# A change to a kernel

A Trainium2 kernel in Tile. Each change is traced through the code before it is run; then its result is given, and at the end why.

## The inputs

From the reference program:

~~~python
D_MODEL = 1024
BATCH = 1
SEQ = 512
DEPTH = 2
D_FF = 2816
EPS = 1e-6
FOURIER_GROUPS = 8
FOURIER_GROUP_DIM = 128
FOURIER_WIDTH = FOURIER_GROUPS * FOURIER_GROUP_DIM
DIL_PAIRS = ((128, 1), (512, 4), (2048, 16))
DIL_HEADS_PER_GROUP = 2
DIL_HEAD_DIM = 64
DIL_HEADS = DIL_HEADS_PER_GROUP * len(DIL_PAIRS)
DIL_WIDTH = DIL_HEADS * DIL_HEAD_DIM
DIL_OUT_WIDTH = DIL_HEADS_PER_GROUP * DIL_HEAD_DIM
DIFF_HEADS = 4
DIFF_HEAD_DIM = 64
DIFF_QK_WIDTH = DIFF_HEADS * 2 * DIFF_HEAD_DIM
DIFF_V_DIM = 2 * DIFF_HEAD_DIM
DIFF_V_WIDTH = DIFF_HEADS * DIFF_V_DIM
SUBLN_EPS = 1e-5
Q_BLOCK = 128
IN_WIDTH = FOURIER_WIDTH + 3 * DIL_WIDTH + 2 * DIFF_QK_WIDTH + DIFF_V_WIDTH
N_BRANCHES = 3
NUM_BUCKETS = 32
MAX_DISTANCE = 1024
N_BIAS_HEADS = DIL_HEADS + DIFF_HEADS
NEG_INF = -1e30
kernel_name = "hybrid_gated_fourier_dilated_diff_encoder"
_drawn_inputs = setup_inputs
def setup_inputs(seed: int = 0) -> dict:
    key = jax.random.key(seed)
    ks = jax.random.split(key, 26)
    def nrm(k, shape, fan_in):
        return jax.random.normal(k, shape, jnp.float32) * (fan_in ** -0.5)
    def gain(k, shape):
        return 1.0 + 0.05 * jax.random.normal(k, shape, jnp.float32)
    L = DEPTH
    return {
        "x": jax.random.normal(ks[0], (BATCH, SEQ, D_MODEL), jnp.float32),
        "g_ffn1": gain(ks[1], (L, D_MODEL)),
        "w_ffn1_gate": nrm(ks[2], (L, D_MODEL, D_FF), D_MODEL),
        "w_ffn1_up": nrm(ks[3], (L, D_MODEL, D_FF), D_MODEL),
        "w_ffn1_down": nrm(ks[4], (L, D_FF, D_MODEL), D_FF),
        "g_mix": gain(ks[5], (L, D_MODEL)),
        "w_in": nrm(ks[6], (L, D_MODEL, IN_WIDTH), D_MODEL),
        "w_gate": nrm(ks[7], (L, D_MODEL, N_BRANCHES * D_MODEL), D_MODEL),
        "b_gate": 0.02 * jax.random.normal(ks[8], (L, N_BRANCHES * D_MODEL), jnp.float32),
        "w_br_a": nrm(ks[9], (L, FOURIER_WIDTH, D_MODEL), FOURIER_WIDTH),
        "w_br_b": nrm(ks[10], (L, DIL_OUT_WIDTH, D_MODEL), DIL_OUT_WIDTH),
        "w_br_c": nrm(ks[11], (L, DIFF_V_WIDTH, D_MODEL), DIFF_V_WIDTH),
        "w_out": nrm(ks[12], (L, D_MODEL, D_MODEL), D_MODEL),
        "lam_q1": 0.1 * jax.random.normal(ks[13], (L, DIFF_HEAD_DIM), jnp.float32),
        "lam_k1": 0.1 * jax.random.normal(ks[14], (L, DIFF_HEAD_DIM), jnp.float32),
        "lam_q2": 0.1 * jax.random.normal(ks[15], (L, DIFF_HEAD_DIM), jnp.float32),
        "lam_k2": 0.1 * jax.random.normal(ks[16], (L, DIFF_HEAD_DIM), jnp.float32),
        "subln_g": gain(ks[17], (L, DIFF_V_DIM)),
        "rel_bias": 0.5 * jax.random.normal(ks[18], (NUM_BUCKETS, N_BIAS_HEADS), jnp.float32),
        "g_ffn2": gain(ks[19], (L, D_MODEL)),
        "w_ffn2_gate": nrm(ks[20], (L, D_MODEL, D_FF), D_MODEL),
        "w_ffn2_up": nrm(ks[21], (L, D_MODEL, D_FF), D_MODEL),
        "w_ffn2_down": nrm(ks[22], (L, D_FF, D_MODEL), D_FF),
        "g_final": gain(ks[23], (D_MODEL,)),
    }
def setup_inputs(seed=0):
    import zlib
    import numpy as np
    out = dict(_drawn_inputs(seed))
    spreads = {}
    factors = {'b_gate': 8.0, 'lam_q1': 3.32, 'lam_k1': 2.879, 'lam_q2': 3.246, 'lam_k2': 3.84}
    for name, (base, spread) in spreads.items():
        noise = np.random.default_rng([zlib.crc32(name.encode()), seed]).standard_normal(out[name].shape)
        drawn = base * np.exp(spread * noise) if base else spread * noise
        out[name] = __import__('jax').numpy.asarray(drawn.astype(out[name].dtype))
    for name, factor in factors.items():
        out[name] = (out[name] * factor).astype(out[name].dtype)
    return out
~~~

## The kernel

This version passes the check below. Parts that the changes do not touch are left out, as marked.

~~~python
import math
from collections import deque
from contextlib import ExitStack
import numpy as np
import concourse.bass as bass
import concourse.tile as tile
from concourse import mybir
from concourse._compat import with_exitstack
F32 = mybir.dt.float32
F32R = mybir.dt.float32r
AF = mybir.ActivationFunctionType
ALU = mybir.AluOpType
P = 128
S = 512
D = 1024
KD = D // P
DFF = 2816
NF = DFF // P
DEPTH = 2
NTB = S // P
EPS = 1e-6
SUBLN_EPS = 1e-5
NDIL = 2
NDIFF = 4
UNITS_IN_FLIGHT = 4
GATES_AHEAD = 4
HEAD_US = 6.0
BUCKETS = 32
MAXDIST = 1024
NEG = -1e30
FGROUPS = ((0, 8), (8, 16), (16, 22))
OH_DIFF, OH_D1, OH_D4, OH_D16, OH_N = 0, 1024, 2048, 2304, 2560
def _bucket(rel):
    half = BUCKETS // 2
    exact = half // 2
    n = np.abs(rel)
    nf = np.maximum(n, 1).astype(np.float32)
    large = exact + (
        np.log(nf / np.float32(exact)) / np.float32(math.log(MAXDIST / exact)) * np.float32(half - exact)
    ).astype(np.int32)
    large = np.minimum(large, half - 1)
    return np.where(rel > 0, half, 0) + np.where(n < exact, n, large)
def _onehot():
    oh = np.zeros((BUCKETS + 1, OH_N), np.float32)
    def put(col, rel, valid):
        if valid:
            oh[int(_bucket(np.array(rel))), col] = 1.0
        else:
            oh[BUCKETS, col] = 1.0
# ... lines 50 to 71 left out
class Estimate:
    def __init__(self):
        self.time = self.ready = 0.0
    def pe(self, us):
        self.time += us
        self.ready = self.time + 0.1
    def engine(self, raw, fixed, each):
        return _Engine(self, raw, fixed, each)
class _Engine:
    def __init__(self, est, raw, fixed, each):
        self.est, self.raw, self.fixed, self.each, self.free = est, raw, fixed, each, 0.0
    def __getattr__(self, name):
        call = getattr(self.raw, name)
        def issue(out, *args, **kwargs):
            n = 1
            for d in out.shape[1:]:
                n *= d
            self.free = max(self.free, self.est.ready) + self.fixed + n * self.each
            self.est.ready = self.free + 0.1
            return call(out, *args, **kwargs)
        return issue
@with_exitstack
def encoder_kernel(ctx: ExitStack, tc: tile.TileContext, I: dict, out: bass.AP):
    nc = tc.nc
    T = nc.tensor
    cpool = ctx.enter_context(tc.tile_pool(name="consts", bufs=1))
    xpool = ctx.enter_context(tc.tile_pool(name="x", bufs=1))
    pairs = ctx.enter_context(tc.tile_pool(name="pairs", bufs=21))
    xspool = ctx.enter_context(tc.tile_pool(name="xs", bufs=KD))
    wpool = ctx.enter_context(tc.tile_pool(name="w", bufs=3))
    tpool = ctx.enter_context(tc.tile_pool(name="t", bufs=6))
    npool = ctx.enter_context(tc.tile_pool(name="n", bufs=1))
    spool = ctx.enter_context(tc.tile_pool(name="s", bufs=4))
    psum = ctx.enter_context(tc.tile_pool(name="ps", bufs=8, space=bass.MemoryType.PSUM))
    dram = ctx.enter_context(tc.tile_pool(name="dr", bufs=1, space=bass.MemoryType.DRAM))
    est = Estimate()
    V, A = est.engine(nc.vector, 0.07, 1.04e-3), est.engine(nc.scalar, 0.2, 0.83e-3)
    G = est.engine(nc.gpsimd, 0.2, 2.4e-3)
    uid = [0]
    def nm(s):
        uid[0] += 1
        return f"{s}{uid[0]}"
    def pair(dtype=F32R, shape=(2, 512)):
        return pairs.tile([P, *shape], dtype, tag="pair", name=nm("pr"))
    def xpair():
        return xspool.tile([P, 2, 512], F32R, tag="xs", name=nm("xs"))
    def tmp():
        return tpool.tile([P, 512], F32, tag="t", name=nm("t"))
    def tma():
        return tpool.tile([P, 512], F32, tag="ta", name=nm("ta"), bufs=8)
    def acc():
        return psum.tile([P, 512], F32, tag="acc", name=nm("acc"))
    def small(n, tag):
        return spool.tile([P, n], F32, tag=tag, name=nm(tag))
    def f(ap):
        return ap.bitcast(F32)
    def split(hi, lo, src):
        A.activation(hi, src, AF.Copy)
        V.tensor_tensor(lo, src, f(hi), op=ALU.subtract)
    def beside(*args, **kwargs):
        t = est.ready
        A.activation(*args, **kwargs)
        est.ready = t
    def splits(parts, at):
        ready = []
        for (hi, lo, src), t in zip(parts, at):
            est.ready = t
            A.activation(hi, src, AF.Copy)
            ready.append(est.ready)
        for (hi, lo, src), t in zip(parts, ready):
            est.ready = t
            V.tensor_tensor(lo, src, f(hi), op=ALU.subtract)
    def mm(ps, w, xx, start, stop, us):
        T.matmul(ps, w, xx, start=start, stop=stop)
        est.pe(us)
    def mm3(ps, w, xx, start, stop, us=0.228):
        mm(ps, w[1], xx[0], start, False, us)
        mm(ps, w[0], xx[1], False, False, us)
        mm(ps, w[0], xx[0], False, stop, us)
    class Op:
        def __init__(self, src, nb, body, sums=False):
            self.src, self.nb, self.body, self.sums = src, nb, body, sums
            self.w, self.done, self.at = None, False, 0.0
        def parts(self, n):
            return [wpool.tile([P, 896], F32R, tag=t, name=nm(t), bufs=4)[:, :n] for t in ("whi", "wlo")]
        def raw(self):
            return wpool.tile([P, 1024], F32, tag="raw", name=nm("raw"), bufs=4)
# ... lines 159 to 195 left out
        def weights(self):
            if self.w is None:
                deque(self.load(), 0)
            return self.w
# ... lines 200 to 202 left out
    later = deque()
    def push(src, nb, body, sums=False):
        op = Op(src, nb, body, sums)
        ops.append(op)
        return op
    def spawn(gen, at=0.0):
        c = [at, gen]
        chains.append(c)
        return c
    def advance(c):
        est.ready = c[0]
        try:
            wait = next(c[1])
            c[0] = est.ready + wait
        except StopIteration:
            chains.remove(c)
# ... lines 219 to 235 left out
    def step():
        ready = [c for c in chains if c[0] <= est.time]
        if ready:
            advance(min(ready, key=lambda c: c[0]))
        elif not fill():
            est.time = min(c[0] for c in chains)
    def until(op):
        while not op.done:
            step()
    def drain():
        while ops or running[0]:
            step()
    def finish(c):
        while c in chains:
            advance(c)
    def run(gens, inflight, at=0.0):
        gens = deque(gens)
        active = []
        while gens or active:
            active = [c for c in active if c in chains]
            if gens and len(active) < inflight:
                active.append(spawn(gens.popleft(), max(at, est.time)))
            elif active:
                step()
    def wk(w, k, n=P):
        per = w[0][0].shape[1] // n
        i, k = divmod(k, per)
        return w[i][0][:, k * n:(k + 1) * n], w[i][1][:, k * n:(k + 1) * n]
    def hl(p):
        return p[:, 0], p[:, 1]
    def project(ps, w, xs, k0=0, first=True, last=True):
        for k in range(len(xs)):
            mm3(ps, wk(w, k0 + k), xs[k], first and k == 0, last and k == len(xs) - 1)
            yield
    def seven(te, to, share):
        sh, sl, a = pair(), pair(), pair()
# ... lines 272 to 276 left out
        sh, sl, a = (t.rearrange("p a (b c) -> p (a b) c", b=2) for t in (sh, sl, a))
# ... lines 278 to 291 left out
        return ((a[:, 0], a[:, 3]), (a[:, 1], b[:, 0]), (a[:, 2], b[:, 1]),
                *((sh[:, i], sl[:, i]) for i in range(4)))
    SEVEN = ((0, 0), (5, 5), (4, 3), (3, 4), (2, 6), (6, 2), (1, 1))
    def sevenfold(po, w, xs, first, last):
        for m, (ww, xx) in enumerate(zip(w, xs)):
            for i, (wi, xi) in enumerate(SEVEN):
                mm3(po[i // 2][:, i % 2 * 256:i % 2 * 256 + 256], (ww[0][:, wi], ww[1][:, wi]), xx[xi],
                    first and m == 0 and i % 2 == 0, last and m == len(xs) - 1 and (i % 2 == 1 or i == 6), 0.12)
                if i % 2:
                    yield
    vecs = cpool.tile([P, I["vecs"].shape[1]], F32, name="vecs")
    nc.sync.dma_start(vecs, I["vecs"])
    x = xpool.tile([P, KD, S], F32, name="x")
    ident = cpool.tile([P, P], F32, name="ident")
    ones = cpool.tile([P, 1], F32, name="ones")
    V.memset(ones, 1.0)
    ones_r = cpool.tile([P, P], F32R, name="ones_r")
    V.tensor_copy(ones_r, ones.to_broadcast([P, P]))
    mhalf = cpool.tile([P, 4], F32, name="mhalf")
    V.memset(mhalf, -0.5)
    halfb = cpool.tile([P, DEPTH * 24], F32, name="halfb")
    cosf = cpool.tile([P, P], F32, name="cosf")
    VEC_G, VEC_B, VEC_SUB = 0, (3 * DEPTH + 1) * KD, (3 * DEPTH + 1) * KD + DEPTH * 24
    def gain(i, k):
        return vecs[:, VEC_G + i * KD + k:VEC_G + i * KD + k + 1]
    def rstd_cols(sq, scale, eps, tag):
        ss = acc()
        for c in range(NTB):
            mm(ss[:, c:c + 1], sq[:, c * P:(c + 1) * P], ones, True, True, 0.21)
        return rstd(ss, NTB, scale, eps, tag)
    def rstd(ss, n, scale, eps, tag):
        v = small(4, tag + "v")
        V.tensor_scalar(v[:, :n], ss[:, :n], scale, eps, op0=ALU.mult, op1=ALU.add)
        r = small(4, tag + "r")
        G.tensor_tensor(r[:, :n], v[:, :n], mhalf[:, :n], op=ALU.pow)
        return r[:, :n]
    def diagonals(cols):
        n = cols.shape[1]
        ch = spool.tile([P, 4], F32R, tag="ch", name=nm("ch"))
        cl = small(4, "cl")
        split(ch[:, :n], cl[:, :n], cols)
        dg = pair()
        for i, c in enumerate((f(ch), cl)):
            V.tensor_tensor(dg[:, i, :n * P].rearrange("p (c q) -> p c q", c=n),
                            ident.unsqueeze(1).to_broadcast([P, n, P]),
                            c[:, :n].unsqueeze(2).to_broadcast([P, n, P]), op=ALU.mult)
        return dg
    def bcast(dg, n=NTB):
        ps = acc()
        mm(ps[:, :n * P], ones_r, dg[:, 1, :n * P], True, False, 0.054 * n)
        mm(ps[:, :n * P], ones_r, dg[:, 0, :n * P], False, True, 0.054 * n)
        return ps
    class Norm:
        def __init__(self, i):
            self.i, self.xs = i, [None] * KD
            self.n = 0
            self.chain = self.rows = None
            self.late = deque()
        def pairs(self, k):
            p = xpair()
            beside(p[:, 0], x[:, k, :], AF.Copy, scale=gain(self.i, k))
            V.scalar_tensor_tensor(p[:, 1], x[:, k, :], gain(self.i, k), f(p[:, 0]),
                                   op0=ALU.mult, op1=ALU.subtract)
            self.xs[k] = hl(p)
        def square(self, k):
            if self.n == 0:
                self.sum = npool.tile([P, 512], F32, tag="sum", name=nm("sum"))
                beside(self.sum, x[:, k, :], AF.Square)
            else:
                sq = tmp()
                beside(sq, x[:, k, :], AF.Square)
                V.tensor_add(self.sum, self.sum, sq)
            self.n += 1
            if self.n == KD:
                self.chain = spawn(self.stats(), min(est.ready, est.time + 6.0))
        def stats(self):
            self.cols = rstd_cols(self.sum, 1.0 / D, EPS, "nr")
            yield 2.0
            dg = diagonals(self.cols)
            yield 2.0
            ps = bcast(dg)
            self.rows = npool.tile([P, 512], F32, tag="rows", name=nm("rows"))
            A.activation(self.rows, ps, AF.Copy)
        def block(self, k):
            self.pairs(k)
            self.square(k)
        def ready(self):
            finish(self.chain)
        def flush(self):
            while self.late:
                self.late.popleft()()
        def then(self, act):
            def wait():
                while self.rows is None:
                    yield 0.2
                self.flush()
            if self.rows is not None and not self.late:
                act()
                return
            self.late.append(act)
            if len(self.late) == 1:
                spawn(wait(), est.time)
# ... lines 394 to 396 left out
    class LastNorm:
        def __init__(self):
            self.sum = [None, None]
        def block(self, k, half):
            cs = slice(half * 256, half * 256 + 256)
            sq = tmp()
            A.activation(sq[:, :256], x[:, k, cs], AF.Square)
            A.activation(x[:, k, cs], x[:, k, cs], AF.Copy, scale=gain(3 * DEPTH, k))
            if k == 0:
                self.sum[half] = npool.tile([P, 256], F32, tag="sum", name=nm("sum"))
                V.tensor_copy(self.sum[half], sq[:, :256])
            elif k < KD - 1:
                V.tensor_add(self.sum[half], self.sum[half], sq[:, :256])
            else:
                spawn(self.finish(half, (self.sum[half], sq)), est.ready)
        def finish(self, half, parts):
            ss = acc()
            for c in range(2):
                for i, sq in enumerate(parts):
                    mm(ss[:, c:c + 1], sq[:, c * P:(c + 1) * P], ones, i == 0, i == 1, 0.21)
            dg = diagonals(rstd(ss, 2, 1.0 / D, EPS, "nr"))
            yield 1.2
# ... lines 419 to 424 left out
    def ffn(l, which, norm, nxt):
        wg, wu, wd = (I[f"w_ffn{which}_{n}"][l] for n in ("gate", "up", "down"))
        wq = I[f"w_ffn{which}_quad"][l]
        hs = [None] * NF
        forms = [j < FGROUPS[-1][0] for j in range(NF)]
        share = []
        def tile_ops(j):
            pg = []
            def gate(w):
                pg.append(acc())
                yield from project(pg[0], w, norm.xs)
            def up(w):
                pu = acc()
                yield from project(pu, w, norm.xs)
                def act():
# ... lines 440 to 445 left out
                    V.tensor_mul(b, b, c)
                    if not forms[j]:
                        h = pair()
                        split(h[:, 0], h[:, 1], b)
                        hs[j] = hl(h)
                    else:
                        hs[j] = b
                        e = j - j % 2
                        if any(j in g[:1] for g in FGROUPS):
                            share.clear()
                        if hs[e] is not None and hs[e + 1] is not None:
                            hs[e] = seven(hs[e], hs[e + 1], share)
                norm.then(act)
            push(wg[j], KD, gate)
            push(wu[j], KD, up)
        def down_ops(o, f0, f1, half=None):
            po = []
            cs = slice(0, 512) if half is None else slice(half * 256, half * 256 + 256)
            us = 0.228 if half is None else 0.12
            def part(a0, a1):
                def body(w):
                    if a0 == f0:
                        po.append(acc())
                    for k in range(a0, a1):
                        mm3(po[0][:, cs], wk(w, k - a0), [t[:, cs] for t in hs[k]], k == f0, k == f1 - 1, us)
                        yield
                    if a1 == f1:
                        V.scalar_tensor_tensor(x[:, o, cs], po[0][:, cs], 0.5, x[:, o, cs],
                                               op0=ALU.mult, op1=ALU.add)
                        if half is not None:
                            nxt.block(o, half)
                        elif f1 == NF:
# ... lines 478 to 480 left out
        def quad_ops(o, f0, f1):
            po = []
            def part(a0, a1):
                def body(w):
                    if a0 == f0:
                        po.extend(acc() for _ in range(4))
                    yield from sevenfold(po, w, [hs[k] for k in range(a0, a1, 2)], a0 == f0, a1 == f1)
                    if a1 == f1:
                        later.append(lambda: combine(po, o))
                push(wq[o // 2][:, a0 * 256:a1 * 256], 2 * (a1 - a0), body, True)
            for a0 in range(f0, f1, 4):
                part(a0, min(a0 + 4, f1))
        def combine(po, o):
            p1, p6, p7, p5, p3, p4, p2 = (po[i // 2][:, i % 2 * 256:i % 2 * 256 + 256] for i in range(7))
            h1, vu, c2, c1 = tmp()[:, :256], tmp(), tmp(), tmp()
            v, u = vu[:, :256], vu[:, 256:]
            A.activation(h1, p1, AF.Copy, scale=0.5)
            V.scalar_tensor_tensor(v, p6, 0.5, h1, op0=ALU.mult, op1=ALU.subtract)
            V.scalar_tensor_tensor(u, p7, 0.5, v, op0=ALU.mult, op1=ALU.add)
            V.scalar_tensor_tensor(c2.rearrange("p (t c) -> p t c", t=2),
                                   p5.unsqueeze(1).to_broadcast([P, 2, 256]), 0.5,
                                   vu.rearrange("p (t c) -> p t c", t=2), op0=ALU.mult, op1=ALU.add)
            V.scalar_tensor_tensor(c2[:, :256], p3, 0.5, c2[:, :256], op0=ALU.mult, op1=ALU.add)
            V.tensor_add(x[:, o + 1, :], x[:, o + 1, :], c2)
            V.scalar_tensor_tensor(c1[:, 256:], p4, 0.5, u, op0=ALU.mult, op1=ALU.subtract)
            V.scalar_tensor_tensor(c1[:, :256], p2, 0.5, h1, op0=ALU.mult, op1=ALU.add)
            V.tensor_add(x[:, o, :], x[:, o, :], c1)
        downs = deque()
        for f0, f1 in FGROUPS:
# ... lines 510 to 513 left out
            if forms[f0]:
                downs.extend((o, f0, f1) for o in range(0, KD, 2))
        for half in (0, 1) if isinstance(nxt, LastNorm) else (None,):
            for o in range(KD):
                down_ops(o, f0, f1, half)
    skewed = []
    def bias_tables():
        rel = cpool.tile([BUCKETS + 1, 10], F32, name="rel")
        V.memset(rel[BUCKETS:BUCKETS + 1, :], NEG)
        nc.sync.dma_start(rel[:BUCKETS, :], I["rel_bias"])
        vecd = dram.tile([10, OH_N], F32, name="vecd")
        for c in range(OH_N // 512):
            oh = tma()
            nc.sync.dma_start(oh[:BUCKETS + 1, :], I["c_onehot"][:, c * 512:(c + 1) * 512])
            yield 6.0
            ps = acc()
            mm(ps[:10, :], rel, oh[:BUCKETS + 1, :], True, True, 0.86)
            tb = tma()
            V.tensor_copy(tb[:10, :], ps[:10, :])
            nc.sync.dma_start(vecd[:, c * 512:(c + 1) * 512], tb[:10, :])
        for head in range(10):
            c0, n, step_, pitch = (
                (OH_D1, 1023, 4, 1536), (OH_D4, 255, 1, 384), (OH_D16, 255, 1, 384)
            )[head // 2] if head < 6 else (OH_DIFF, 1023, 1, 1152)
            sk = dram.tile([P, pitch], F32, name=f"skew{head}")
            nc.sync.dma_start(
                bass.AP(tensor=sk.tensor, offset=sk.offset, ap=[[pitch + step_, P], [1, n]]),
                bass.AP(tensor=vecd.tensor, offset=vecd.offset + head * OH_N + c0, ap=[[0, P], [1, n]]))
            skewed.append(sk)
            yield 3.0
    def toeplitz(dst, head, base, n):
        nc.sync.dma_start(dst, skewed[head][:, base:base + n])
    def token_major(l, norm, name, n, evict):
        ps = []
        def body(kk):
            def go(w):
                if kk == 0:
                    ps.extend(acc() for _ in range(NTB))
                for tb in range(NTB):
                    for k2 in range(2):
                        k = 2 * kk + k2
                        xx = tuple(t[:, tb * P:(tb + 1) * P] for t in norm.xs[k])
                        ww = wk(w, k2, n)
                        mm3(ps[tb][:, :n], xx, ww, k == 0, k == KD - 1, 0.228 * n / 512)
                        yield
                if kk == KD // 2 - 1:
# ... lines 560 to 564 left out
        return op
    def feature_tile(l, norm, t, scale, use):
        def body(w):
            ps = acc()
            yield from project(ps, w, norm.xs)
            norm.ready()
            o = tmp()
            if scale is None:
                V.tensor_mul(o, ps, norm.rows)
            else:
                V.scalar_tensor_tensor(o, ps, scale, norm.rows, op0=ALU.mult, op1=ALU.mult)
            use(o)
        return push(I["w_in"][l][t], KD, body)
    HALF = (slice(0, 64), slice(64, 128))
    def stack_query(view, q2, src):
        for m in range(2):
            own, other = HALF[m], HALF[1 - m]
            A.activation(view(q2[own, m]), src[own], AF.Copy)
            V.tensor_tensor(view(q2[other, m]), src[own], view(f(q2[own, m])), op=ALU.subtract)
    kzs = deque()
    for i in range(2):
        kz = cpool.tile([P, 2, 512], F32R, name=f"kz{i}")
        for m in range(2):
            nc.gpsimd.memset(f(kz[HALF[1 - m], m]), 0.0)
        kzs.append(kz)
    def stack_key(src):
        kz = kzs[0]
        kzs.rotate(1)
        k2 = pair()
        for m in range(2):
            own, other = HALF[m], HALF[1 - m]
            A.activation(kz[own, m], src[own], AF.Copy)
            V.tensor_tensor(k2[own, m], src[own], f(kz[own, m]), op=ALU.subtract)
            A.activation(k2[other, m], src[own], AF.Copy)
        return kz, k2
    def stacked(ps, q2, cols, key, m):
        kz, k2 = key
        mm(ps, q2[:, m, cols], k2[:, m], True, False, 0.228)
        mm(ps, q2[:, m, cols], kz[:, m], False, True, 0.228)
    def by4(ap):
        return ap.rearrange("p (u r) -> p r u", r=4)
    def fourier_tables():
        chan = pair()
        raw = tma()
        nc.sync.dma_start(raw[:, :256], I["c_chan"])
        split(chan[:, 0, :256], chan[:, 1, :256], raw[:, :256])
        pos = []
        for i in range(2):
            raw = tma()
            nc.sync.dma_start(raw, I["c_pos"][i])
            t = pair()
            split(t[:, 0], t[:, 1], raw)
            pos.append(t)
        return chan, pos
    def fold(norm, eo):
        def evict(ps):
            for b in range(2):
                a0 = tma()
                A.activation(a0, ps[b], AF.Copy, scale=norm.cols[:, b:b + 1])
                for par in range(2):
                    t = tma()
                    V.scalar_tensor_tensor(t, ps[b + 2], norm.cols[:, b + 2:b + 3], a0, op0=ALU.mult,
                                           op1=(ALU.add, ALU.subtract)[par])
                    p = pair()
                    split(p[:, 0], p[:, 1], t)
                    eo[par].append(p)
        return evict
    def fourier_group(g, eo, chan, pos, ya):
        gs = slice(g % 4 * P, (g % 4 + 1) * P)
        z = acc()
        z4 = z.rearrange("p (h n) -> p h n", h=4)
        for par in range(2):
            for b in range(2):
                bs = slice(b * 256, (b + 1) * 256)
                e = eo[par][b]
                mm3(z4[:, par:4:2, :], (e[:, 0, gs], e[:, 1, gs]),
                    (pos[par][:, 0, bs], pos[par][:, 1, bs]), b == 0, b == 1, 0.108)
        zp = pair()
        split(zp[:, 0], zp[:, 1], z)
        zn = small(1, "zn")
        V.tensor_copy(zn, z[:, 256:257])
        yield 0.1
        pq = acc()
        for i in range(2):
            hs = slice(i * 256, (i + 1) * 256)
            cs = slice(i * P, (i + 1) * P)
            mm3(pq[:, hs], (chan[:, 0, cs], chan[:, 1, cs]), (zp[:, 0, hs], zp[:, 1, hs]), True, True, 0.108)
        mm(pq[:, 256:257], cosf, zn, True, True, 0.21)
        q = tma()
        A.activation(q[:, :256], pq[:, 256:], AF.Copy)
        y = tma()
        V.tensor_tensor(y[:, :256].rearrange("p (j r) -> p r j", r=2),
                        pq[:, :256].rearrange("p (r j) -> p r j", r=2),
                        q[:, :256].rearrange("p (r j) -> p r j", r=2), op=ALU.subtract)
        V.tensor_tensor(y[:, 510:256:-2], pq[:, 1:128], q[:, 1:128], op=ALU.add)
        V.tensor_tensor(y[:, 511:256:-2], pq[:, 128:256], q[:, 128:256], op=ALU.add)
        V.tensor_copy(y[:, 0:1], pq[:, 0:1])
        V.tensor_copy(y[:, 256:257], q[:, 0:1])
# ... lines 663 to 665 left out
    def dilated_inputs(l, norm):
        d = {}
        def values(ps):
            v0 = pair(F32, (NTB, P))
            vt = pair(F32, (NTB, 256))
            for tb in range(NTB):
                r = norm.cols[:, tb:tb + 1]
                A.activation(v0[:, tb, :], ps[tb][:, :P], AF.Copy, scale=r)
                A.activation(vt[:, tb, :], ps[tb][:, P:384], AF.Copy, scale=r)
            vd = dram.tile([S, 256], F32, name=nm("vd"))
            nc.sync.dma_start(vd.rearrange("(t p) c -> p t c", p=P), vt)
            v12 = pair(F32, (4, 2, 2, 64))
            nc.sync.dma_start(v12, vd.rearrange("(u r) (g s c) -> u r g s c", r=4, g=2, s=2))
            d["v0"], d["v12"] = v0, v12
        def query(g):
            def use(q):
                if g == 0:
                    q0 = d["q0"] = pair()
                    stack_query(lambda ap: ap.rearrange("p (r u) -> p r u", r=4), q0, by4(q))
                else:
                    if g == 1:
                        d["q12"] = pair(F32)
                    A.activation(d["q12"][:, g - 1].rearrange("p (r u) -> p r u", r=4), by4(q), AF.Copy)
            return use
        def key(g):
            def use(k):
                if g == 0:
                    d["k0"] = stack_key(k)
                else:
                    if g == 1:
                        d["k12"] = pair(F32)
                    A.activation(d["k12"][:, g - 1].rearrange("p (r u) -> p r u", r=4), by4(k), AF.Copy)
            return use
        def push_values():
            token_major(l, norm, "w_vb", 384, values)
        def push_qk():
            for g in range(3):
                feature_tile(l, norm, g, 0.125, query(g))
                op = feature_tile(l, norm, 3 + g, None, key(g))
            return op
        return d, push_values, push_qk
    def dilated_bias(s):
        b0 = pair(F32, (1024,))
        toeplitz(b0[:, :515], s, 508, 515)
        toeplitz(b0[:, 516:644], 2 + s, 127, P)
        toeplitz(b0[:, 644:772], 4 + s, 127, P)
        return b0
    def dilated_unit(d, po, s, r, bias):
        q0, k0, q12, k12, v0, v12 = (d[n] for n in ("q0", "k0", "q12", "k12", "v0", "v12"))
        sl = slice(s * 64, s * 64 + 64)
        rs = slice(r * P, (r + 1) * P)
        if s not in bias:
            bias[s] = dilated_bias(s)
        b0 = bias[s]
        la, lb = acc(), acc()
        stacked(la, q0, rs, k0, s)
        for g in range(2):
            mm(lb[:, g * P:(g + 1) * P], q12[sl, g, rs], k12[sl, g, rs], True, True, 0.216)
        ta, tb_ = tma(), tma()
        m1, m2 = small(1, "m1"), small(1, "m2")
        V.tensor_tensor_reduce(ta, la, b0[:, 3 - r:515 - r], -1.0, 3e38, ALU.add, ALU.min, m1)
        V.tensor_tensor_reduce(tb_[:, :256], lb[:, :256], b0[:, 516:772], -1.0, m1, ALU.add, ALU.min, m2)
        s2 = small(2, "s2")
        A.activation(ta, ta, AF.Exp, bias=m2, scale=-1.0, accum_out=s2[:, 0:1])
        A.activation(tb_[:, :256], tb_[:, :256], AF.Exp, bias=m2, scale=-1.0, accum_out=s2[:, 1:2])
        yield 0.1
        z = small(1, "z")
        V.tensor_add(z, s2[:, 0:1], s2[:, 1:2])
        V.reciprocal(z, z)
        V.tensor_scalar(ta, ta, z, None, op0=ALU.mult)
        V.tensor_scalar(tb_[:, :256], tb_[:, :256], z, None, op0=ALU.mult)
        yield 0.1
        qa, qb_ = acc(), acc()
        for c in range(4):
            T.transpose(qa[:, c * P:(c + 1) * P], ta[:, c * P:(c + 1) * P], ident)
            est.pe(0.109)
        for g in range(2):
            T.transpose(qb_[:, g * P:(g + 1) * P], tb_[:, g * P:(g + 1) * P], ident)
            est.pe(0.109)
        pa, pb = tma(), tma()
        A.activation(pa, qa, AF.Copy)
        V.tensor_copy(pb[:, :256], qb_[:, :256])
        yield 0.1
        for c in range(4):
            mm(po[sl, rs], v0[:, c, sl], pa[:, c * P:(c + 1) * P], c == 0, False, 0.108)
        for g in range(2):
            mm(po[sl, rs], v12[:, r, g, s, :], pb[:, g * P:(g + 1) * P], False, g == 1, 0.108)
    def diff_inputs(l, norm):
        lam_init = 0.8 - 0.6 * math.exp(-0.3 * l)
        d = {"vc": [], "y": [None] * NDIFF}
        lq = tma()
        nc.sync.dma_start(lq[:, :256], bass.AP(tensor=I["lam"].tensor, offset=I["lam"].offset + l * 256,
                                               ap=[[0, P], [1, 256]]))
        e2 = small(2, "e2")
        lt = tma()
        for i in range(2):
            V.tensor_tensor_reduce(lt[:, :64], lq[:, 128 * i:128 * i + 64], lq[:, 128 * i + 64:128 * i + 128],
                                   1.0, 0.0, ALU.mult, ALU.add, e2[:, i:i + 1])
        A.activation(e2, e2, AF.Exp)
        nlam = d["nlam"] = small(1, "nlam")
        V.scalar_tensor_tensor(nlam, e2[:, 1:2], -lam_init, e2[:, 0:1], op0=ALU.add, op1=ALU.subtract)
        gs = d["gs"] = small(1, "gs")
        V.tensor_scalar(gs, vecs[:, VEC_SUB + l:VEC_SUB + l + 1], 1.0 - lam_init, None, op0=ALU.mult)
        def values(ps):
            for tb in range(NTB):
                r = norm.cols[:, tb:tb + 1]
                t = pair()
                A.activation(t[:, 0], ps[tb], AF.Copy, scale=r)
                V.scalar_tensor_tensor(t[:, 1], ps[tb], r, f(t[:, 0]), op0=ALU.mult, op1=ALU.subtract)
                d["vc"].append(t)
        token_major(l, norm, "w_vc", 512, values)
        return d
    def diff_qk(l, norm, d, h):
        def keep(name):
            def use(t):
                if name == "q":
                    d["bias", h] = pair(F32, (1024,))
                    toeplitz(d["bias", h][:, :896], 6 + h, 127, 896)
                    d[name, h] = pair()
                    stack_query(lambda ap: ap, d[name, h], t)
                else:
                    d[name, h] = stack_key(t)
            return use
        feature_tile(l, norm, 6 + h, 0.125, keep("q"))
        return feature_tile(l, norm, 10 + h, None, keep("k"))
    def diff_unit(d, h, b, hd):
        while not d["qk", h].done:
            yield 0.2
        est.ready = max(est.ready, d["qk", h].at)
        yield 0.0
        if "po" not in hd:
            hd["po"] = acc()
        bias, po, qp, kp = d["bias", h], hd["po"], d["q", h], d["k", h]
        bb, b2 = b // 2, b % 2
        bs = slice(b * P, (b + 1) * P)
        es = []
        z = small(2, "z2")
        for m in range(2):
            lg = acc()
            stacked(lg, qp, bs, kp, m)
            e = tma()
            mx = small(1, "mx")
            V.tensor_tensor_reduce(e, lg, bias[:, 384 - b * P:896 - b * P], -1.0, 3e38, ALU.add, ALU.min, mx)
            A.activation(e, e, AF.Exp, bias=mx, scale=-1.0, accum_out=z[:, m:m + 1])
            es.append(e)
        yield 0.1
        V.reciprocal(z, z)
        V.tensor_mul(z[:, 1:2], z[:, 1:2], d["nlam"])
        V.tensor_scalar(es[0], es[0], z[:, 0:1], None, op0=ALU.mult)
        V.scalar_tensor_tensor(es[0], es[1], z[:, 1:2], es[0], op0=ALU.mult, op1=ALU.add)
        yield 0.1
        if b2 == 0:
            hd["a", bb] = pair(F32R, (NTB, 256)), pair(F32R, (NTB, 256))
        ah, al = hd["a", bb]
        tr = acc()
        for c in range(NTB):
            T.transpose(tr[:, c * P:(c + 1) * P], es[0][:, c * P:(c + 1) * P], ident)
            est.pe(0.216)
        dst = slice(b2 * P, (b2 + 1) * P)
        tr3 = tr.rearrange("p (c q) -> p c q", c=NTB)
        A.activation(ah[:, :, dst], tr3, AF.Copy)
        V.tensor_tensor(al[:, :, dst], tr3, f(ah[:, :, dst]), op=ALU.subtract)
        hd["done"] = hd.get("done", 0) + 1
# ... lines 829 to 833 left out
        for c in range(NTB):
            hs = slice(h * P, (h + 1) * P)
            mm3(po[:, bb * 256:(bb + 1) * 256], (d["vc"][c][:, 0, hs], d["vc"][c][:, 1, hs]),
                (ah[:, c, :], al[:, c, :]), c == 0, c == NTB - 1, 0.108)
        if bb == 1:
            d["ln", h] = spawn(diff_norm(d, h, po), est.ready)
    def diff_norm(d, h, po):
        sq = tma()
        A.activation(sq, po, AF.Square)
        yield 0.1
        cols = rstd_cols(sq, 1.0 / P, SUBLN_EPS, "sr")
# ... lines 845 to 847 left out
        rb = bcast(dg)
        rs = tma()
        A.activation(rs, rb, AF.Copy)
        o = tma()
        V.scalar_tensor_tensor(o, po, d["gs"], rs, op0=ALU.mult, op1=ALU.mult)
        y = pair()
        split(y[:, 0], y[:, 1], o)
        d["y"][h] = hl(y)
    def gate(l, norm, b, o, use):
        def body(w):
            ps = acc()
            yield from project(ps, w, norm.xs)
            norm.ready()
            t = tmp()
            V.tensor_mul(t, ps, norm.rows)
            c = l * 24 + b * KD + o
            A.activation(t, t, AF.Tanh, bias=halfb[:, c:c + 1], scale=0.5)
            use(t)
        return push(I["w_gate"][l][b * KD + o], KD, body)
    def branch(src, nb, ys, use):
        def body(w):
            ps = acc()
            yield from project(ps, w, ys())
            use(ps)
        return push(src, nb, body)
    def mix(l, norm, nxt):
        chan, pos = fourier_tables()
        eos = [([], []), ([], [])]
        ya = [None] * KD
        a0 = token_major(l, norm, "w_a0", 512, fold(norm, eos[0]))
        dd, push_values, push_qk = dilated_inputs(l, norm)
        push_values()
        until(a0)
        a1 = token_major(l, norm, "w_a1", 512, fold(norm, eos[1]))
        dqk = push_qk()
        def groups(half):
            run([fourier_group(4 * half + g, eos[half], chan, pos, ya) for g in range(4)], 2, est.ready)
        groups(0)
        until(a1)
        groups(1)
        until(dqk)
        m = [None] * KD
        ts = [{} for _ in range(3)]
        def gated(t, y, out):
            V.scalar_tensor_tensor(out, t, 1.0, y, op0=ALU.add, op1=ALU.mult)
        def hold(b, o):
            return lambda t: ts[b].__setitem__(o, t)
        def keep(o):
            def use(y):
                if o % 2 == 0:
                    p = pair(F32)
                    m[o], m[o + 1] = p[:, 0], p[:, 1]
                A.activation(m[o], y, AF.Copy)
            return use
        def add(o):
            def use(y):
                t = ts[1][o]
                gated(t, y, t)
                V.tensor_add(m[o], m[o], t)
            return use
        for o in range(KD):
            branch(I["w_br_a"][l][o], KD, lambda: ya, keep(o))
        c = diff_inputs(l, norm)
        c["qk", 0] = diff_qk(l, norm, c, 0)
        po = acc()
        bias = {}
        run([dilated_unit(dd, po, s, r, bias) for s in range(2) for r in range(4)], 2)
        yb = pair()
        A.activation(by4(yb[:, 0]), po.rearrange("p (r u) -> p r u", r=4), AF.Copy)
        V.tensor_tensor(by4(yb[:, 1]), po.rearrange("p (r u) -> p r u", r=4), by4(f(yb[:, 0])), op=ALU.subtract)
        until(c["qk", 0])
        o = 0
        for h in range(1, NDIFF + 1):
            if h < NDIFF:
                c["qk", h] = diff_qk(l, norm, c, h)
            for _ in range(2):
                gate(l, norm, 0, o, lambda t, o=o: gated(t, m[o], m[o]))
                gate(l, norm, 1, o, hold(1, o))
                branch(I["w_br_b"][l][o], 1, lambda: [hl(yb)], add(o))
                o += 1
        for o in range(GATES_AHEAD):
            gate(l, norm, 2, o, hold(2, o))
        hds = [{} for _ in range(NDIFF)]
        run([diff_unit(c, h, b, hds[h]) for h in range(NDIFF) for b in range(NTB)], UNITS_IN_FLIGHT)
        merged = [None] * KD
        def merge(o):
            def use(y):
                t = ts[2][o]
                gated(t, y, t)
                V.tensor_add(t, m[o], t)
                mp = pair()
                split(mp[:, 0], mp[:, 1], t)
                merged[o] = hl(mp)
            return use
        def heads():
            for h in range(NDIFF):
                finish(c["ln", h])
            return c["y"]
        for o in range(KD):
            if o + GATES_AHEAD < KD:
                gate(l, norm, 2, o + GATES_AHEAD, hold(2, o + GATES_AHEAD))
            branch(I["w_br_c"][l][o], 4, heads, merge(o))
        def out_op(o):
            def body(w):
                ps = acc()
                yield from project(ps, w, merged)
                V.scalar_tensor_tensor(x[:, o, :], ps, 0.5, x[:, o, :], op0=ALU.mult, op1=ALU.add)
                nxt.block(o)
            push(I["w_out"][l][o], KD, body)
        for o in range(KD):
            out_op(o)
    norm, nxt = Norm(0), Norm(1)
# ... lines 960 to 972 left out
    est.time = HEAD_US
    def squares():
        for k in range(KD):
            norm.square(k)
            yield 0.0
    spawn(squares(), est.time)
    nc.sync.dma_start(ident, I["c_ident"])
    nc.sync.dma_start(cosf, I["c_chan"][:, :P])
    V.tensor_scalar(halfb, vecs[:, VEC_B:VEC_B + DEPTH * 24], 0.5, None, op0=ALU.mult)
    tables = spawn(bias_tables(), 40.0)
    for l in range(DEPTH):
# ... lines 984 to 988 left out
        mix(l, norm, nxt)
        norm, nxt = nxt, Norm(3 * l + 3) if l + 1 < DEPTH else LastNorm()
        ffn(l, 2, norm, nxt)
        drain()
        norm, nxt = nxt, Norm(3 * l + 4) if l + 1 < DEPTH else None
    while chains:
        step()
def _tiles(w):
    L, K, N = w.shape
    return w.reshape(L, K // P, P, N // P, P).transpose(0, 3, 2, 1, 4).reshape(L, N // P, P, K)
def _quads(w):
    L, K, N = w.shape
    b = w.reshape(L, K // 256, 2, P, N // 256, 2, P).transpose(0, 4, 3, 1, 2, 5, 6)
    q = np.stack([b[..., 0, 1, :], b[..., 0, 0, :], b[..., 1, 0, :], b[..., 1, 1, :]], 4)
    return q.reshape(L, N // 256, P, 2 * K)
def _layout(i):
    L = DEPTH
# ... lines 1006 to 1022 left out
    for l in range(L):
        for n in ("g_ffn1", "g_mix", "g_ffn2"):
            cols.append(i[n][l].reshape(KD, P).T)
    cols.append(i["g_final"].reshape(KD, P).T)
    for l in range(L):
        cols.append(i["b_gate"][l].reshape(24, P).T)
    for l in range(L):
        cols.append(i["subln_g"][l].reshape(1, P).T)
    a["vecs"] = np.concatenate(cols, 1)
    a["lam"] = np.stack([i["lam_q1"], i["lam_k1"], i["lam_q2"], i["lam_k2"]], 1)
# ... lines 1033 to 1038 left out
def kernel(**inputs):
    import concourse.bacc as bacc
    from concourse.bass_utils import run_bass_kernel_spmd
    arrays = _layout({k: np.asarray(v) for k, v in inputs.items()})
    nc = bacc.Bacc("TRN2", target_bir_lowering=False, num_devices=1, dynamic_dma_scratch_size=1024)
    aps = {
        k: nc.dram_tensor(f"in_{k}", v.shape, mybir.dt.from_np(v.dtype), kind="ExternalInput").ap()
        for k, v in arrays.items()
    }
    out = nc.dram_tensor("out_0", (D, S), F32, kind="ExternalOutput").ap()
# ... lines 1049 to 1054 left out
~~~

## The check

Each version is built for the chip and then run in the instruction-level simulator with its race detector on. The run must end, and the outputs must be finite and agree with the reference within bounds. A version can fail by a data race, a semaphore race, a deadlock, NaN or inf, wrong values, a read of memory that it has not written, or a refusal by the build. The simulator fills memory that was never written with NaN and refuses most reads of bytes that still belong to an earlier tile. Tile gives a tile its slot at its first write; tiles of one tag take their slots in the order in which the code first writes them, while other ready work may be reordered; a deadlock over slots is found when the kernel is built.

## Change 1, to the kernel above

~~~diff
--- before.py
+++ after.py
@@ -710,46 +710,56 @@
         toeplitz(b0[:, 516:644], 2 + s, 127, P)
         toeplitz(b0[:, 644:772], 4 + s, 127, P)
         return b0
-    def dilated_unit(d, po, s, r, bias):
+    def dilated_unit(d, po, r, bias):
         q0, k0, q12, k12, v0, v12 = (d[n] for n in ("q0", "k0", "q12", "k12", "v0", "v12"))
-        sl = slice(s * 64, s * 64 + 64)
         rs = slice(r * P, (r + 1) * P)
-        if s not in bias:
-            bias[s] = dilated_bias(s)
-        b0 = bias[s]
-        la, lb = acc(), acc()
-        stacked(la, q0, rs, k0, s)
+        if not bias:
+            bias.extend(dilated_bias(s) for s in range(2))
+        la, lb = [acc(), acc()], acc()
+        for s in range(2):
+            stacked(la[s], q0, rs, k0, s)
         for g in range(2):
-            mm(lb[:, g * P:(g + 1) * P], q12[sl, g, rs], k12[sl, g, rs], True, True, 0.216)
-        ta, tb_ = tma(), tma()
-        m1, m2 = small(1, "m1"), small(1, "m2")
-        V.tensor_tensor_reduce(ta, la, b0[:, 3 - r:515 - r], -1.0, 3e38, ALU.add, ALU.min, m1)
-        V.tensor_tensor_reduce(tb_[:, :256], lb[:, :256], b0[:, 516:772], -1.0, m1, ALU.add, ALU.min, m2)
-        s2 = small(2, "s2")
-        A.activation(ta, ta, AF.Exp, bias=m2, scale=-1.0, accum_out=s2[:, 0:1])
-        A.activation(tb_[:, :256], tb_[:, :256], AF.Exp, bias=m2, scale=-1.0, accum_out=s2[:, 1:2])
+            for s in range(2):
+                mm(lb[:, s * 256 + g * P:s * 256 + (g + 1) * P], q12[HALF[s], g, rs], k12[HALF[s], g, rs],
+                   True, True, 0.216)
+        ta, tb = [tma(), tma()], tma()
+        z = small(2, "z")
+        for s in range(2):
+            bs = slice(s * 256, s * 256 + 256)
+            m1, m2 = small(1, "m1"), small(1, "m2")
+            V.tensor_tensor_reduce(ta[s], la[s], bias[s][:, 3 - r:515 - r], -1.0, 3e38, ALU.add, ALU.min, m1)
+            V.tensor_tensor_reduce(tb[:, bs], lb[:, bs], bias[s][:, 516:772], -1.0, m1, ALU.add, ALU.min, m2)
+            s2 = small(2, "s2")
+            A.activation(ta[s], ta[s], AF.Exp, bias=m2, scale=-1.0, accum_out=s2[:, 0:1])
+            A.activation(tb[:, bs], tb[:, bs], AF.Exp, bias=m2, scale=-1.0, accum_out=s2[:, 1:2])
+            V.tensor_add(z[:, s:s + 1], s2[:, 0:1], s2[:, 1:2])
         yield 0.1
-        z = small(1, "z")
-        V.tensor_add(z, s2[:, 0:1], s2[:, 1:2])
         V.reciprocal(z, z)
-        V.tensor_scalar(ta, ta, z, None, op0=ALU.mult)
-        V.tensor_scalar(tb_[:, :256], tb_[:, :256], z, None, op0=ALU.mult)
+        for s in range(2):
+            bs = slice(s * 256, s * 256 + 256)
+            V.tensor_scalar(ta[s], ta[s], z[:, s:s + 1], None, op0=ALU.mult)
+            V.tensor_scalar(tb[:, bs], tb[:, bs], z[:, s:s + 1], None, op0=ALU.mult)
         yield 0.1
-        qa, qb_ = acc(), acc()
-        for c in range(4):
-            T.transpose(qa[:, c * P:(c + 1) * P], ta[:, c * P:(c + 1) * P], ident)
-            est.pe(0.109)
-        for g in range(2):
-            T.transpose(qb_[:, g * P:(g + 1) * P], tb_[:, g * P:(g + 1) * P], ident)
-            est.pe(0.109)
-        pa, pb = tma(), tma()
-        A.activation(pa, qa, AF.Copy)
-        V.tensor_copy(pb[:, :256], qb_[:, :256])
+        pt = []
+        for i, t in enumerate((*ta, tb)):
+            q = acc()
+            for c in range(4):
+                T.transpose(q[:, c * P:(c + 1) * P], t[:, c * P:(c + 1) * P], ident)
+                est.pe(0.109)
+            p = tma()
+            if i == 2:
+                V.tensor_copy(p, q)
+            else:
+                A.activation(p, q, AF.Copy)
+            pt.append(p)
         yield 0.1
-        for c in range(4):
-            mm(po[sl, rs], v0[:, c, sl], pa[:, c * P:(c + 1) * P], c == 0, False, 0.108)
-        for g in range(2):
-            mm(po[sl, rs], v12[:, r, g, s, :], pb[:, g * P:(g + 1) * P], False, g == 1, 0.108)
+        for c in range(6):
+            for s in range(2):
+                if c < 4:
+                    v, p = v0[:, c, HALF[s]], pt[s][:, c * P:(c + 1) * P]
+                else:
+                    v, p = v12[:, r, c - 4, s, :], pt[2][:, s * 256 + (c - 4) * P:s * 256 + (c - 3) * P]
+                mm(po[HALF[s], rs], v, p, c == 0, c == 5, 0.108)
     def diff_inputs(l, norm):
         lam_init = 0.8 - 0.6 * math.exp(-0.3 * l)
         d = {"vc": [], "y": [None] * NDIFF}
@@ -910,8 +920,8 @@
         c = diff_inputs(l, norm)
         c["qk", 0] = diff_qk(l, norm, c, 0)
         po = acc()
-        bias = {}
-        run([dilated_unit(dd, po, s, r, bias) for s in range(2) for r in range(4)], 2)
+        bias = []
+        run([dilated_unit(dd, po, r, bias) for r in range(4)], 2)
         yb = pair()
         A.activation(by4(yb[:, 0]), po.rearrange("p (r u) -> p r u", r=4), AF.Copy)
         V.tensor_tensor(by4(yb[:, 1]), po.rearrange("p (r u) -> p r u", r=4), by4(f(yb[:, 0])), op=ALU.subtract)
~~~

### Trace

1. The diff, hunk by hunk.
 - Signature: `dilated_unit(d, po, r, bias)` handles both heads; `bias` becomes a list of two `pair` tiles filled on the first unit.
 - Logits: `la` becomes two `acc` tiles (one bank each). One `acc` tile `lb` now holds four 128-column blocks, at `s * 256 + g * P`.
 - Softmax: `ta` is two `tma` tiles and `tb` one full tile; `z` is `small(2, "z")`; `m1`, `m2`, `s2` are taken per head.
 - Transposes: three rounds of `q = acc()` and `p = tma()`, four transposes each.
 - Output: twelve matmuls into `po`, the heads alternating.
 - `mix`: `bias = []`, four units, two in flight.

2. Bias. On the first trip `bias` is empty, so `bias.extend(dilated_bias(s) for s in range(2))` writes both tiles with no yield between. Each receives columns 0:515, 516:644 and 644:772. Reads are `3 - r:515 - r`: r=0 gives 3:515, r=3 gives 0:512. The other read is 516:772. Column 515 is never written; is it read? The largest index is 514, so no.

3. Pair slots (21). Both bias tiles are now live together. The dilated inputs hold v0, v12, q0, k2, q12 and k12, six. If `ya` takes eight (its lines are left out), then while the `w_br_a` branches run there are 8 + 6 + 2 bias + at most 4 for `m` = 20. The `w_vc` tiles are written by ops pushed after those branches, so `ya` has its last reader first: 6 + 2 + 4 + 4, plus three for `diff_qk` head 0, gives 19. The last `ya` reader precedes each later allocation in code order, so no cycle appears on the printed lines.

4. `acc` slots (8). Two units could hold 3 + 3, `po` one, and a background op some. Can a unit hold its logits across a yield while waiting for more? All readers of `la[0]`, `la[1]` and `lb` come before the first `yield 0.1`, in the segment that writes them. Each `q` is read by `A.activation(p, q, AF.Copy)` or `V.tensor_copy(p, q)` before the next `q`. Nothing but `po` crosses a yield.

5. `ta` slots (8). Units A and B hold three each, 6. In A's transpose segment `p` for round 0 is the seventh and round 1 the eighth. Round 2 needs a slot, and `ta[0]` of A had its last reader, the round-0 transposes, earlier in code. So a slot comes free without depending on `p` of round 2. Afterwards A holds three `p` and B three logits. No cycle.

6. Small tiles, four per tag. `m1`, `m2` and `s2` are two per unit and die inside the segment. `z` crosses yields, one per unit, two in flight. Each column is written by `V.tensor_add(z[:, s:s + 1], s2[:, 0:1], s2[:, 1:2])` before `V.reciprocal(z, z)`. Nothing is read unwritten.

7. The four `lb` matmuls, by hand, in issue order:
 - g=0, s=0: `q12[0:64, 0, rs]`, output `lb[:, 0:128]`.
 - g=0, s=1: `q12[64:128, 0, rs]`, output `lb[:, 256:384]`.
 - g=1, s=0: partitions 0:64, output `lb[:, 128:256]`.
 - g=1, s=1: partitions 64:128, output `lb[:, 384:512]`.
 `lb` is [128, 512] fp32 = 2048 bytes per partition, exactly one bank. Contents: every matmul has start and stop true. Each start clears written-bits for the bank but leaves the data, and no block is added to afterwards, so the values would be sound if the writes were ordered.

8. Are they ordered? The contraction is 64 rows. Head 0's operands start at partition 0 and head 1's at partition 64, so they occupy row tiles (0,0) and (64,0) of the array. The Trainium skill, in its TensorE page, says matmuls on distinct row groups run concurrently, starting about 4 ns apart. Its PSUM page says different row tiles may not write one PSUM bank at the same time, that software must synchronise them, and that on one bank × quadrant this raises a collision or silently gives wrong sums.
 All four outputs cover partitions 0 to 127, so every quadrant is shared. Disjoint columns do not help, since the rule is per bank × quadrant.

9. Does anything stand between matmuls s=0 and s=1? Both are issued by `mm`, whose body is `T.matmul(...)` and `est.pe(us)`; the latter is only Python bookkeeping. Tile gives two TensorE instructions on one tile queue order alone, and queue order is not enough across row tiles. No vector or scalar instruction lies between them. The loop `for g` / `for s` puts different row tiles back to back in three adjacent pairs: 0 to 64, 64 to 0, 0 to 64.

10. Compare the removed lines. `mm(lb[:, g * P:(g + 1) * P], q12[sl, g, rs], k12[sl, g, rs], ...)` had one `s` per unit, so one `lb` tile took matmuls from a single row tile, and the other head had its own bank. The separation by tile is what went away with the merged `lb`.

11. `stacked(la[s], ...)`. `q2[:, m, cols]` and `k2[:, m]` use all 128 partitions and the heads write separate tiles. One row tile, two banks: sound.

12. `po`. Matmul (c, s) writes `po[HALF[s], rs]`: s=0 is partitions 0:64, quadrants 0 and 1; s=1 is 64:128, quadrants 2 and 3. Does the start at (0,1) clear head 0's open sum? Clearing covers only the quadrants written, so head 0's bits stay. The contraction is 128 rows for both, so these are different column tiles of one bank, which the skill allows. The twelve matmuls have no yield among them, so another unit's start cannot fall between; it clears bits over finished columns, not data.

13. Indices after the transposes. `tb` column s·256 + g·128 becomes `pt[2]` at the same column, and c=4, 5 read s·256 + (c−4)·128: for s=1, c=5, 384:512. `tb` is fully written by its two 256-column halves. `v12[:, r, c - 4, s, :]` matches the old `g`. These agree.

14. Weighing. Slots, written bytes and the softmax arithmetic hold up. The fault is step 8: two row tiles write one bank with nothing ordering them, in every unit from the first. It is expected to be reported as a PSUM conflict before any value is compared. What remains uncertain is whether the race detector models row-tile concurrency; if it executes matmuls strictly in order, the values would come out right.

Verdict before the run: it fails with a data race (chance of passing: 20 in 100).

### Result

The version failed with a data race.

~~~text
PsumBankConflict: PSUM bank conflict (core 0): PE WRITE(acc866_4558) and the earlier PE WRITE(acc866_4558) both use PSUM bank 7, partitions 0-31, and nothing orders them: the earlier instruction is PE instruction #2478 and engine PE is only synchronized with PE instructions through #2411. PSUM collision: two Tensor Engine matmuls from different row tiles (stationary operands at SBUF partitions 0 and 64, tiling mode 64x128) write the same PSUM bank quadrant (partitions 0-127 and 0-127) without ordering. The PE array runs different row tiles of one tiling mode concurrently; on trn2 this is NRT error 1004 (PSUM_COLLISION) at 4 or more fp32 columns per matmul and silently wrong sums at 1-2 columns.
Prior Instruction I-4563 :  PE Matmult wait:S[Activation_49]>=329 out=[dt.float32@acc866_4558_set:[[512, 128], [1, 128]]] in=[dt.float32@pr838_4430_set:[[1024, 64], [1, 128]], dt.float32@pr830_4391_set:[[1024, 64], [1, 128]]] start_tensor_calc=True stop_tensor_calc=True tile_size=(64, 128) tile_position=(0, 0) 
Current Instruction I-4564 :  PE Matmult out=[dt.float32@acc866_4558_set+256:[[512, 128], [1, 128]]] in=[dt.float32@pr838_4430_set+65536:[[1024, 64], [1, 128]], dt.float32@pr830_4391_set+65536:[[1024, 64], [1, 128]]] start_tensor_calc=True stop_tensor_calc=True tile_size=(64, 128) tile_position=(64, 0) 
~~~

## Trying a fix

Step 8 found it. In the message, I-4563 at tile_position (0, 0) is head 0's g=0 matmul. I-4564 at (64, 0) is head 1's, written 256 columns further in acc866, the merged lb. Each head's short logits need their own PSUM tile.

~~~diff
--- before.py
+++ after.py
@@ -716,10 +716,10 @@
         if not bias:
             bias.extend(dilated_bias(s) for s in range(2))
-        la, lb = [acc(), acc()], acc()
+        la, lb = [acc(), acc()], [acc(), acc()]
         for s in range(2):
             stacked(la[s], q0, rs, k0, s)
         for g in range(2):
             for s in range(2):
-                mm(lb[:, s * 256 + g * P:s * 256 + (g + 1) * P], q12[HALF[s], g, rs], k12[HALF[s], g, rs],
+                mm(lb[s][:, g * P:(g + 1) * P], q12[HALF[s], g, rs], k12[HALF[s], g, rs],
                    True, True, 0.216)
         ta, tb = [tma(), tma()], tma()
@@ -729,5 +729,5 @@
             m1, m2 = small(1, "m1"), small(1, "m2")
             V.tensor_tensor_reduce(ta[s], la[s], bias[s][:, 3 - r:515 - r], -1.0, 3e38, ALU.add, ALU.min, m1)
-            V.tensor_tensor_reduce(tb[:, bs], lb[:, bs], bias[s][:, 516:772], -1.0, m1, ALU.add, ALU.min, m2)
+            V.tensor_tensor_reduce(tb[:, bs], lb[s][:, :256], bias[s][:, 516:772], -1.0, m1, ALU.add, ALU.min, m2)
             s2 = small(2, "s2")
             A.activation(ta[s], ta[s], AF.Exp, bias=m2, scale=-1.0, accum_out=s2[:, 0:1])
~~~

Each bank of short logits now takes one row tile, and two live tiles never share a bank. A unit writes four logit banks instead of three. With po and the four of token_major that makes nine against eight, but head 0's reductions need nothing from the last lb, so a slot comes free without a cycle. Pair slots stay near 20 of 21, resting partly on left-out lines; that, or a value fault hidden so far, is the remaining risk. Chance of passing: 86 in 100.

The patched version passed the check.

The run confirms that the conflict is gone and that four logit tiles per unit build without a deadlock and give values within bounds; the patched version was not run on a chip. The patch cures the fault and orders nothing between the heads' matmuls by itself, though the last `lb` may have to wait for a free slot. It gives up the shared bank for `lb`. The nine-against-eight count assumes, from left-out scheduling lines, that `token_major` holds its four tiles then. No other printed place needs mending.

## Why change 1 failed

The deciding rule comes from the Trainium skill (PSUM page): matmuls from different row tiles of one tiling mode may not write one PSUM bank and quadrant without ordering, and disjoint columns give no protection.

In the passing kernel `sl` was fixed for a unit, so each `lb` tile took matmuls from one row tile.

A chip would be harmed: the skill records PSUM_COLLISION, error 1004, at 4 or more fp32 columns. This kernel on a chip is not run.

The trace in hindsight. Steps 7 to 9 decided it and hold, and step 10 correctly names the lost separation.

Step 14's doubt whether the detector models row-tile concurrency is settled: it does. Step 3's count of 20 rests on left-out lines for `ya`. The alternating-head `po` matmuls, cleared in step 12 as column tiles, stand unchanged in the patched version, which passed the simulator; on a chip they are not run.

To carry over. When a change merges per-head PSUM tiles or interleaves heads whose operands start at different partitions, check each matmul's row tile (start partition and contraction rows). Where different row tiles of one tiling mode would write the same bank and quadrant, give each row tile its own bank or order the writes with a wait or an explicit drain, even if the output columns are disjoint.
